# A change to a kernel

A Trainium2 kernel in Tile for eight cores. Each change is traced through the code before it is run; then its result is given, and at the end why.

## The inputs

From the reference program:

~~~python
D_MODEL = 1024
BATCH = 1
SEQ = 128
DEPTH = 2
DEC_BATCH = 1
DEC_SEQ = 512
PAST_LEN = 256
GRID_W = 64
HEAD_DIM = 64
N_Q_HEADS = 8
N_KV_HEADS = 2
GQA_GROUP = N_Q_HEADS // N_KV_HEADS
ATTN_WIDTH = N_Q_HEADS * HEAD_DIM
KV_WIDTH = N_KV_HEADS * HEAD_DIM
CONV_WIDTH = D_MODEL // 2
CONV_K = 3
POOL_WIDTH = D_MODEL // 2
POOL_WINDOWS = (2, 4, 8, 16)
POOL_GROUP = POOL_WIDTH // len(POOL_WINDOWS)
MIX_WIDTH = CONV_WIDTH + ATTN_WIDTH
EVEN_IN = 3 * CONV_WIDTH + ATTN_WIDTH + 2 * KV_WIDTH
ODD_IN = ATTN_WIDTH + 2 * KV_WIDTH + POOL_WIDTH
EVEN_SPLITS = (CONV_WIDTH, 2 * CONV_WIDTH, 3 * CONV_WIDTH, 3 * CONV_WIDTH + ATTN_WIDTH, 3 * CONV_WIDTH + ATTN_WIDTH + KV_WIDTH)
ODD_SPLITS = (ATTN_WIDTH, ATTN_WIDTH + KV_WIDTH, ATTN_WIDTH + 2 * KV_WIDTH)
Q_BLOCK = 128
WINDOW = 128
D_FF = 2816
N_EXPERTS = 8
TOP_K = 2
D_FF_EXPERT = 1024
ROPE_THETA = 10000.0
EPS = 1e-6
N_EVEN = (DEPTH + 1) // 2
N_ODD = DEPTH // 2
kernel_name = 'hybrid_flow_prefix_trunk'
~~~

The reference program's inputs, by name, type and shape, before any split over the cores:

~~~text
x_prompt: bfloat16 [1, 128, 1024]
x_sample: bfloat16 [1, 512, 1024]
cache_k: bfloat16 [1, 2, 2, 256, 64]
cache_v: bfloat16 [1, 2, 2, 256, 64]
c: bfloat16 [1, 1024]
c_ctx: bfloat16 [1024]
norm1: bfloat16 [2, 1024]
norm2: bfloat16 [2, 1024]
w_mod: bfloat16 [2, 1024, 6144]
b_mod: bfloat16 [2, 6144]
ev_w_in: bfloat16 [1, 1024, 2304]
ev_conv: bfloat16 [1, 3, 512]
ev_q_norm: bfloat16 [1, 64]
ev_k_norm: bfloat16 [1, 64]
ev_w_out: bfloat16 [1, 1024, 1024]
od_w_in: bfloat16 [1, 1024, 1280]
od_q_norm: bfloat16 [1, 64]
od_k_norm: bfloat16 [1, 64]
od_sink: bfloat16 [1, 8]
od_pool_w: bfloat16 [1, 4, 128, 128]
od_pool_scale: bfloat16 [1, 512]
od_w_out: bfloat16 [1, 1024, 1024]
ffn_w1: bfloat16 [1, 1024, 2816]
ffn_w3: bfloat16 [1, 1024, 2816]
ffn_w2: bfloat16 [1, 2816, 1024]
moe_router: bfloat16 [1, 1024, 8]
moe_router_b: bfloat16 [1, 8]
moe_w1: bfloat16 [1, 8, 1024, 1024]
moe_w3: bfloat16 [1, 8, 1024, 1024]
moe_w2: bfloat16 [1, 8, 1024, 1024]
~~~

## The kernel

This version passes the check below. Parts that the changes do not touch are left out, as marked.

~~~python
import numpy as np
import ml_dtypes
from concourse import mybir, bass
BF = mybir.dt.bfloat16
F32 = mybir.dt.float32
F16 = mybir.dt.float16
I32 = mybir.dt.int32
U32 = mybir.dt.uint32
AL = mybir.AluOpType
AF = mybir.ActivationFunctionType
AX = mybir.AxisListType
EPS = 1e-6
R8 = ("core_a", "core_b", "hbm")
NEG = -1e30
def input_shard_spec():
    return {
        "x_prompt": (None, None, R8),
        "x_sample": (None, None, R8),
        "cache_k": (None, None, "core_a", None, None),
        "cache_v": (None, None, "core_a", None, None),
        "norm1": (None, R8),
        "norm2": (None, R8),
# ... lines 23 to 35 left out
TAGS = {'zqk0': 'zqk', 'zqk1': 'zqk', 'zb0': 'zb', 'zb1': 'zb', 'zsq0': 'zsq', 'zsq1': 'zsq', 'rq0': 'rq', 'rq1': 'rq', 't10': 't1', 't11': 't1', 't20': 't2', 't21': 't2', 'qT0': 'qT', 'qT1': 'qT', 'dg0': 'dg', 'dg1': 'dg', 'pkv0': 'pkv', 'pkv1': 'pkv', 'pov0': 'pov', 'pov1': 'pov', 'pks0': 'pks', 'pks1': 'pks', 'pok0': 'pok', 'pok1': 'pok', 'rc0': 'rc', 'rc1': 'rc', 'tbkv0': 'tbkv', 'tbkv1': 'tbkv', 'rbca': 'b0', 'rbcb': 'b1', 'rbcc': 'b0', 'rbcd': 'b1', 'X0': 'xa', 'X2': 'xa', 'X1': 'xb', 'X3': 'xb', 'E00': 'e0', 'E01': 'e1', 'E02': 'e2', 'E03': 'e3', 'E10': 'e0', 'E11': 'e1', 'El0': 'e2', 'El1': 'e3', 'rbcf0': 'b1', 'rbcm0': 'b1', 'sq00': 'sq', 'sq01': 'sq', 'sq10': 'sq', 'sq11': 'sq'}
for _n in ('zqk0', 'zqk1', 'rq0', 'rq1', 'z1', 'z2', 'rc0', 'rc1', 'cvv', 'U', 't10', 't11', 't20', 't21', 'a32', 'fo'):
    TAGS[_n] = 'f'
for _i in range(3):
    TAGS[f'hf{_i}'] = f'hm{_i}'
for _i in range(4):
    TAGS[f'pay{_i}'] = 'pay'
TAGS['mp0'] = TAGS['mp1'] = TAGS['fb'] = 'mp'
TAGS['wo3'] = 'we3'
TAGS['wokv'] = 'wekv'
TAGS['gc'] = 'ga'
TAGS['zsq0'] = TAGS['zsq1'] = 'sq'
TAGS['dT'] = 'cgb'
TAGS['xd'] = 'bgb'
TAGS['tbv1'] = 'tbkv'
BUFS = {'f': 7, 'pay': 2}
def _constants():
    c = {}
    c["ident"] = np.eye(128)
    c["ones"] = np.ones((128, 128))
    blk = np.zeros((128, 128))
    blk[:64, :64] = 1.0 / 64
    blk[64:, 64:] = 1.0 / 64
    c["blk"] = blk
    rt = np.zeros((128, 128))
    for b in range(2):
        for a in range(2):
            for j in range(16):
                i0 = b * 64 + a * 32 + j
                i1 = i0 + 16
                rt[i1, i0] = -1.0
                rt[i0, i1] = 1.0
    c["rt"] = rt
    t = np.arange(512)
    inv = 10000.0 ** (-np.arange(16) / 16.0)
    pos = np.stack([t // 64, t % 64], 0)
    ang = np.zeros((64, 512))
    for a in range(2):
        for h in range(2):
            for j in range(16):
                ang[a * 32 + h * 16 + j] = pos[a] * inv[j]
    ang = np.concatenate([ang, ang], 0)
    c["cos"] = np.cos(ang)
    c["sin"] = np.sin(ang)
    i = np.arange(128)
    c["mprev"] = np.where(i[None, :] >= i[:, None], 0.0, NEG)
    c["mnext"] = np.where(i[None, :] <= i[:, None], 0.0, NEG)
    names = ["ident", "ones", "blk", "rt", "cos", "sin", "mprev", "mnext"]
    off, o = {}, 0
    for n in names:
        off[n] = (o, c[n].shape[1])
        o += c[n].shape[1]
    big = np.concatenate([c[n].astype(np.float16 if n in ("cos", "sin", "rt") else ml_dtypes.bfloat16).view(np.uint16) for n in names], 1)
    bands = np.zeros((4, 128, 11, 128))
    def band(n, w):
        m = np.zeros((n, n))
        for tt in range(n):
            lo = min(max(tt - w // 2, 0), n)
            hi = min(max(tt - w // 2 + w, 0), n)
            m[lo:hi, tt] = 1.0 / (hi - lo)
            m[tt, tt] -= 1.0
        return m
    blocks = []
    for tt in range(4):
        for ss in (tt - 1, tt, tt + 1):
            if 0 <= ss < 4:
                blocks.append((tt, ss))
    for g, w in enumerate((2, 4, 8, 16)):
        m = band(512, w)
        for bi, (tt, ss) in enumerate(blocks):
            bands[g, :, bi] = m[ss * 128:(ss + 1) * 128, tt * 128:(tt + 1) * 128]
        bands[g, :, 10] = band(128, w)
    bands = bands.astype(ml_dtypes.bfloat16)
    ids = np.tile(np.arange(8, dtype=np.float32)[:, None, None], (1, 128, 1))
    return big, off, bands, blocks, ids
def kernel(tc, ins, outs):
    nc = tc.nc
    V, S, T, P, Y = nc.vector, nc.scalar, nc.tensor, nc.gpsimd, nc.sync
    pid = nc.partition_id()
    G8 = [list(range(8))]
    big, off, bands, blocks, ids = _constants()
    big_d = nc.inline_tensor(big, name="cst_big")
    bands_d = nc.inline_tensor(bands, name="cst_bands")
    ids_d = nc.inline_tensor(ids, name="cst_ids")
    SEG = ((0, 512, 0), (512, 640, 1))
    with tc.sbuf_pool(name="sb", bufs=1) as sb, tc.psum_pool(name="ps", bufs=4) as psp:
        def tl(shape, dt, name):
            tag = TAGS.get(name, name)
            return sb.tile(list(shape), dt, name=name, tag=tag, bufs=BUFS.get(tag, 1))
        cnt = [0]
        def ps(dt=F32):
            cnt[0] += 1
            n = 1024 if dt == F32 else 2048
            return psp.tile([128, n], dt, tag="s2", name=f"ps{cnt[0]}")
# ... lines 130 to 143 left out
        SYNC = mybir.DependencyInfo(mybir.DependencyClass.Sync, mybir.DependencyReason.DATA)
        def ld(out, in_, eng=None):
            d = (eng or Y).dma_start(out=out, in_=in_)
            if gate[0] is not None:
                tc.add_manual_dep(d.ins, gate[0].ins.name, SYNC, reason="load after exchange")
            return d
# ... lines 150 to 152 left out
        wms = [sb.tile([128, 8, 6, 128], BF, tag="wm", name=f"wm{l}") for l in range(2)]
        def load_mod(l, a):
            ld(wms[l][:, :, a, :], ins["w_mod"][l].rearrange("(p k) (a c) -> p k a c", p=128, a=6)
               [:, :, a, bass.ds(pid * 128, 128)])
        load_mod(0, 1)
        load_mod(0, 0)
        cst = tl([128, big.shape[1]], mybir.dt.uint16, "cst")
        ld(cst[:, 0:512], big_d[:, 0:512], S)
        K = {n: cst[:, o:o + w].bitcast(F16 if n in ("cos", "sin", "rt") else BF) for n, (o, w) in off.items()}
# ... lines 162 to 176 left out
        wev = tl([128, 8, 64], BF, "wev")
# ... lines 178 to 182 left out
        gq = tl([128, 2], BF, "gq")
        ck = tl([128, 2, 2, 64], BF, "ck")
        cv = tl([128, 2, 2, 64], BF, "cv")
        cw = tl([64, 3], BF, "cw")
        kgb = tl([128, 2, 64], BF, "kgb")
        weo = tl([128, 8, 128], BF, "weo")
        wf = sb.tile([128, 8704], BF, tag="wbig", name="wf")
# ... lines 190 to 192 left out
        wo3 = tl([128, 8, 128], BF, "wo3")
        wot = tl([128, 8, 192], BF, "wot")
        wokv = tl([128, 8, 256], BF, "wokv")
        bnd = tl([128, 11, 128], BF, "bnd")
        poolw = tl([128, 64], BF, "poolw")
        psc = tl([64, 1], BF, "psc")
        snk = tl([128, 1], BF, "snk")
        woo = tl([128, 8, 128], BF, "woo")
        rw = tl([128, 8], BF, "rw")
        rb = tl([128, 8], BF, "rb")
        myid = tl([128, 1], F32, "myid")
        wx1 = tl([128, 8, 1024], BF, "wx1")
        wx3 = tl([128, 8, 1024], BF, "wx3")
        wx2 = sb.tile([128, 8, 1024], BF, tag="wbig", name="wx2")
        def load_pre():
            for l, (qn, kn) in enumerate((("ev_q_norm", "ev_k_norm"), ("od_q_norm", "od_k_norm"))):
                ld(gq[0:64, l:l + 1], ins[qn][0].unsqueeze(1), S)
                ld(gq[64:128, l:l + 1], ins[kn][0].unsqueeze(1), S)
            ld(cst[:, 512:], big_d[:, 512:], S)
            for l in range(2):
                ld(ck[:, l], ins["cache_k"][0, l, 0].rearrange("(j p) d -> p j d", p=128), S)
                ld(cv[:, l], ins["cache_v"][0, l, 0].rearrange("(j p) d -> p j d", p=128), S)
            ld(cw[:], ins["ev_conv"][0].rearrange("j c -> c j"), S)
        def load_g1():
            ld(we1[:, :, 0:64], evin[:, :, bass.ds(p64 + 512, 64)])
            ld(we2[:], evin[:, :, bass.ds(p64 + 1024, 64)])
            ld(we1[:, :, 64:128], evin[:, :, bass.ds(p64, 64)])
            eo = ins["ev_w_out"][0]
            ld(weo[0:64], eo[0:512, :].rearrange("(r p) c -> p r c", p=64))
            ld(weo[64:128], eo[512:1024, :].rearrange("(r p) c -> p r c", p=64))
            for a in range(2, 6):
                load_mod(0, a)
            ld(wekv[:], evin[:, :, 2048:2304])
            for l, kn in enumerate(("ev_k_norm", "od_k_norm")):
                ld(kgb[:, l], ins[kn][0].partition_broadcast(128))
            for k in range(0, 8, 4):
                ld(wf1[:, k:k + 4], ins["ffn_w1"][0].rearrange("(k p) c -> p k c", p=128)[:, k:k + 4])
                ld(wf3[:, k:k + 4], ins["ffn_w3"][0].rearrange("(k p) c -> p k c", p=128)[:, k:k + 4])
        def load_g2():
            ld(wf2[:, 0:2], ins["ffn_w2"][0, 0:256].rearrange("(k p) c -> p k c", p=128))
            ld(wf2[0:96, 2], ins["ffn_w2"][0, 256:352])
            for a in (1, 0, 2, 3, 4, 5):
                load_mod(1, a)
            ld(wo3[:, :, 0:64], odin[:, :, bass.ds(p64, 64)])
            ld(wo3[:, :, 64:128], odin[:, :, bass.ds(h64 + 512, 64)])
            ld(wot[:, :, 0:64], odin[:, :, bass.ds(h64 + 640, 64)])
            ld(wot[:, :, 64:192], odin[:, :, bass.ds((pid // 2) * 128 + 768, 128)])
            ld(bnd[:], bands_d[bass.ds(pid // 2, 1)].rearrange("o p b c -> p (o b) c"))
            ld(poolw[:], ins["od_pool_w"][0, 0])
            ld(psc[:], ins["od_pool_scale"][0].unsqueeze(1))
            ld(snk[:], ins["od_sink"][0].partition_broadcast(128))
            ld(rw[:], ins["moe_router"][0][bass.ds(pid * 128, 128), :])
            ld(rb[:], ins["moe_router_b"][0].partition_broadcast(128))
            ld(myid[:], ids_d[bass.ds(pid, 1)].rearrange("o p c -> p (o c)"))
        def load_g3():
            ld(wokv[:], odin[:, :, 512:768])
            oo = ins["od_w_out"][0]
            ld(woo[64:128], oo[0:512, :].rearrange("(r p) c -> p r c", p=64))
            ld(woo[0:64], oo[512:1024, :].rearrange("(r p) c -> p r c", p=64))
            for k in range(0, 8, 2):
                ld(wx1[:, k:k + 2], ins["moe_w1"][0, 0].rearrange("(k p) c -> p k c", p=128)[:, k:k + 2])
                ld(wx3[:, k:k + 2], ins["moe_w3"][0, 0].rearrange("(k p) c -> p k c", p=128)[:, k:k + 2])
            for k in range(0, 8, 2):
                ld(wx2[:, k:k + 2], ins["moe_w2"][0, 0].rearrange("(k p) c -> p k c", p=128)[:, k:k + 2])
        with tc.collective(replica_groups=G8, shared_outs=shared, sems=9) as cc:
            sems = list(cc.sems)
            def xchg(out, in_, i, **kw):
                inc = cc.remote_dma_broadcast_einops(out, in_, remote_sem=sems[i], **kw)
                cc.wait_inc(sems[i], inc, acquire=[out])
            cs = tl([128, 8, 2], BF, "cs")
            for i in range(2):
                S.activation(cs[:, :, i], cr[:, i], AF.Silu)
            pv = ps(BF)
            T.transpose(pv[:, 0:16], vr[:], ident[0:16, 0:16])
# ... lines 267 to 270 left out
            def do_mod(l, parts):
                pm = ps()
                for i, a in enumerate(parts):
                    for k in range(8):
                        T.matmul(pm[:, 2 * i:2 * i + 2], wms[l][:, k, a, :], cs[:, k, :], start=(k == 0), stop=(k == 7))
                a0, n = 6 * l + parts[0], len(parts)
                V.tensor_tensor(mod[:, a0:a0 + n, :], pm[:, 0:2 * n].rearrange("p (a c) -> p a c", c=2),
                                vt[:, a0:a0 + n].unsqueeze(2).to_broadcast([128, n, 2]), AL.add)
                for j, a in ((0, 1), (1, 4)):
                    if a in parts:
                        nn = vt[:, 12 + 2 * j + l:13 + 2 * j + l]
                        V.tensor_scalar(gsm[:, 2 * l + j, :], mod[:, 6 * l + a, :], 1.0, nn, AL.add, AL.mult)
            do_mod(0, [0, 1])
            X = [tl([128, 640], F32, f"X{i}") for i in range(4)]
            px = ps(BF)
            for t in range(5):
                T.transpose(px[:, t * 128:(t + 1) * 128], xt[:, t, :], ident)
            V.tensor_copy(X[0][:], px[:, 0:640])
            def gain_q(l):
                g = tl([128, 1], F32, f"gf{l}")
                V.tensor_copy(g[:], gq[:, l:l + 1])
                V.tensor_scalar_mul(g[0:64], g[0:64], 0.125)
                rtg = tl([128, 128], F16, f"rtg{l}")
                V.tensor_scalar_mul(rtg[:], K["rt"], g[:])
                cg = tl([128, 512], F16, f"cg{l}")
                V.tensor_scalar_mul(cg[:], K["cos"], g[:])
                return g, rtg, cg
            VT = [tl([128, 7, 65], F16, f"VT{l}") for l in range(2)]
            kT = [tl([65, 896], F16, f"kT{l}") for l in range(2)]
            gains = []
            cdg = tl([64, 3, 64], F16, "cdg")
            def setup_attn():
              gains.append(gain_q(0))
              gains.append(gain_q(1))
              cwf = tl([64, 3], F32, "cwf")
              P.tensor_copy(cwf[:], cw[:])
              for j in range(3):
                  P.tensor_scalar_mul(cdg[:, j], ident[0:64, 0:64], cwf[:, j:j + 1])
              for l in range(2):
                P.memset(VT[l][:, :, 64:65], 1.0)
                P.memset(kT[l][64:65, :], 1.0)
                P.tensor_copy(VT[l][:, 5:7, 0:64], cv[:, l])
                pk = ps(BF)
                for j in range(2):
                    T.transpose(pk[0:64, j * 128:(j + 1) * 128], ck[:, l, j, :], ident)
                V.tensor_copy(kT[l][0:64, 640:896], pk[0:64, 0:256])
            def make_A(xT, l, j, dst, si, pay):
                gs = gsm[:, 2 * l + j, :]
                sh = mod[:, 6 * l + 3 * j, :]
                for (a, b, c) in SEG:
                    S.activation(pay[:, a:b], xT[:, a:b], AF.Identity, scale=gs[:, c:c + 1])
                V.tensor_copy(pay[:, 640:642], sh)
                sq = tl([128, 640], BF, f"sq{l}{j}")
                V.tensor_tensor(sq[:], xT[:], xT[:], AL.mult)
                pq = ps()
                for t in range(5):
                    T.matmul(pq[:, t:t + 1], sq[:, t * 128:(t + 1) * 128], ones[:, 0:1], start=True, stop=True)
                V.tensor_copy(pay[:, 642:652].bitcast(F32), pq[:, 0:5])
                if j == 1 and l == 1:
                    a32 = tl([128, 640], F32, "a32")
                    for (a, b, c) in SEG:
                        V.tensor_scalar_mul(a32[:, a:b], xT[:, a:b], gs[:, c:c + 1])
                    rwf = tl([128, 8], F32, "rwf")
                    V.tensor_copy(rwf[:], rw[:])
                    pl = ps()
                    for t in range(5):
                        T.matmul(pl[:, t * 8:(t + 1) * 8], a32[:, t * 128:(t + 1) * 128], rwf[:], start=True, stop=True)
                    for c in range(2):
                        T.matmul(pl[:, 40 + 8 * c:48 + 8 * c], sh[:, c:c + 1].to_broadcast([128, 128]), rwf[:], start=True, stop=True)
                    V.tensor_copy(pay[:, 652:764].bitcast(F32), pl[:, 0:56])
                xchg(recv[dst].bitcast(mybir.dt.uint16), pay[:].bitcast(mybir.dt.uint16), si, repeat="R p f -> S p R f")
            def rsqrt(dst, x, n, name):
                y = tl([128, n], F32, "ny" + name)
                t_ = tl([128, n], F32, "nt" + name)
                V.tensor_scalar(y[:].bitcast(I32), x.bitcast(I32), -0.5, 1597463007.0, AL.mult, AL.add)
                for it in range(2):
                    V.tensor_tensor(t_[:], y[:], y[:], AL.mult)
                    V.scalar_tensor_tensor(t_[:], t_[:], -0.5, x, AL.mult, AL.mult)
                    V.scalar_tensor_tensor(dst if it == 1 else y[:], t_[:], 1.5, y[:], AL.add, AL.mult)
            def stats(g, name, n=5):
                st = tl([128, n], F32, "st" + name)
                gate[0] = V.tensor_reduce(st[:], g[:, :, 642:642 + 2 * n].bitcast(F32).rearrange("p r t -> p t r"), AX.X, AL.add)
                rs = tl([128, 5], F32, "rs" + name)
                x_ = tl([128, 5], F32, "sx" + name)
                V.tensor_scalar(x_[:], st[:, 0:5], 1.0 / 1024, EPS, AL.mult, AL.add)
                rsqrt(rs[:], x_[:], 5, name)
                r16 = tl([128, 5], F16, "rh" + name)
                V.tensor_copy(r16[:], rs[:])
                return st, rs, r16
            def bcast(r16, name):
                pr = ps()
                for t in range(5):
                    T.matmul(pr[:, t * 128:(t + 1) * 128], r16[:, t:t + 1].to_broadcast([128, 128]), ident, start=True, stop=True)
                rbc = tl([128, 640], F32, "rbc" + name)
                S.copy(rbc[:], pr[:, 0:640])
                return rbc
            def warm(src, n):
                p = ps()
                for i in range(n):
                    T.matmul(p[:, 0:512], src[:, 0:128], src[:, 0:512], start=True, stop=True)
            def proj(w, g, c0, m, nsh=2):
                p = ps()
                for k in range(8):
                    T.matmul(p[0:m, 0:512], w[:, k, c0:c0 + m], g[:, k, 0:512], start=(k == 0), stop=(k == 7))
                for k in range(8):
                    T.matmul(p[0:m, 512:640 + nsh], w[:, k, c0:c0 + m], g[:, k, 512:640 + nsh], start=(k == 0), stop=(k == 7))
                return p
            def biascol(p, m, name):
                b = tl([128, 2], F32, "bc" + name)
                S.copy(b[0:m], p[0:m, 640:642])
                return b
            def qk_prep(p, rbc, l):
                g, rtg, cg = gains[l]
                b = biascol(p, 128, f"qk{l}")
                z = tl([128, 640], F32, f"zqk{l}")
                V.tensor_tensor(z[:], p[:, 0:640], rbc[:], AL.mult)
                zb = tl([128, 640], F16, f"zb{l}")
                sq = tl([128, 640], BF, f"zsq{l}")
                for (a, bb, c) in SEG:
                    S.activation(sq[:, a:bb], z[:, a:bb], AF.Square, bias=b[:, c:c + 1])
                for (a, bb, c) in SEG:
                    S.activation(zb[:, a:bb], z[:, a:bb], AF.Identity, bias=b[:, c:c + 1])
                pn = ps()
                for t in range(5):
                    T.matmul(pn[:, 2 * t:2 * t + 2], sq[:, t * 128:(t + 1) * 128], blk[:, 0:65:64], start=True, stop=True)
                x_ = tl([128, 10], F32, f"qx{l}")
                V.tensor_scalar(x_[:], pn[:, 0:10], EPS, None, AL.add)
                r16 = tl([128, 5, 2], F16, f"qr{l}")
                rsqrt(r16[:].rearrange("p a b -> p (a b)"), x_[:], 10, f"q{l}")
                rq = ps()
                for t in range(5):
                    for hh in range(2):
                        T.matmul(rq[64 * hh:64 * hh + 64, t * 128:(t + 1) * 128], r16[:, t, hh:hh + 1].to_broadcast([128, 64]), ident, start=True, stop=True)
                prt = ps()
                T.matmul(prt[:, 0:512], rtg[:], zb[:, 0:512], start=True, stop=True)
                t1 = tl([128, 512], F32, f"t1{l}")
                P.tensor_tensor(t1[:], zb[:, 0:512], cg[:], AL.mult)
                t2 = tl([128, 512], F32, f"t2{l}")
                V.tensor_tensor(t2[:], prt[:, 0:512], K["sin"], AL.mult)
                V.tensor_tensor(t1[:], t1[:], t2[:], AL.add)
                qT = tl([65, 640], F16, f"qT{l}")
                V.tensor_tensor(kT[l][0:64, 0:512], t1[64:128], rq[64:128, 0:512], AL.mult)
                V.tensor_tensor(qT[0:64, 0:512], t1[0:64], rq[0:64, 0:512], AL.mult)
                V.scalar_tensor_tensor(kT[l][0:64, 512:640], zb[64:128, 512:640], g[64:128], rq[64:128, 512:640], AL.mult, AL.mult)
                V.scalar_tensor_tensor(qT[0:64, 512:640], zb[0:64, 512:640], g[0:64], rq[0:64, 512:640], AL.mult, AL.mult)
                return qT
            def tok_bias(g, w, n, name, conds=(0, 1)):
                p = ps()
                b = tl([128, len(conds), n], F32, "tb" + name)
                for i, c in enumerate(conds):
                    for k in range(8):
                        T.matmul(p[:, i * 512:i * 512 + n], g[:, k, 640 + c:641 + c].to_broadcast([128, 128]), w[:, k, :],
                                 start=(k == 0), stop=(k == 7))
                    S.copy(b[:, i], p[:, i * 512:i * 512 + n])
                return b
            def prompt_kv(g, wkv, rs, l):
                tb = tok_bias(g, wkv, 256, f"kv{l}", conds=(1,))
                p = ps()
                for k in range(8):
                    T.matmul(p[:, 0:256], g[:, k, 512:640], wkv[:, k, :], start=(k == 0), stop=(k == 7))
                z = tl([128, 256], F32, f"pkv{l}")
                V.scalar_tensor_tensor(z[:], p[:, 0:256], rs[:, 4:5], tb[:, 0], AL.mult, AL.add)
                ov = tl([128, 128], BF, f"pov{l}")
                V.tensor_copy(ov[:], z[:, 128:256])
                Y.dma_start(out=outs[3][0, l].rearrange("h t d -> t h d"), in_=ov[:].rearrange("p (h d) -> p h d", h=2))
                s2 = tl([128, 2, 64], F32, f"pks{l}")
                zk = z[:, 0:128].rearrange("p (h d) -> p h d", h=2)
                P.tensor_tensor(s2[:], zk, zk, AL.mult)
                r2 = tl([128, 2], F32, f"pkr{l}")
                V.tensor_reduce(r2[:], s2[:], AX.X, AL.add)
                V.tensor_scalar(r2[:], r2[:], 1.0 / 64, EPS, AL.mult, AL.add)
                r2b = tl([128, 2], F32, f"pkq{l}")
                rsqrt(r2b[:], r2[:], 2, f"p{l}")
                r2 = r2b
                ok = tl([128, 2, 64], BF, f"pok{l}")
                for h in range(2):
                    V.scalar_tensor_tensor(ok[:, h], z[:, h * 64:(h + 1) * 64], r2[:, h:h + 1], kgb[:, l], AL.mult, AL.mult)
                Y.dma_start(out=outs[2][0, l].rearrange("h t d -> t h d"), in_=ok[:])
            ACTE = AF.Exp
            def attn(l, qT, pay):
                k_ = kT[l]
                v_ = VT[l]
                odd = l == 1
                mxs = tl([128, 5], F16, f"mxs{l}")
                def qmax(qt):
                    p = ps()
                    lq = qT[0:64, qt * 128:(qt + 1) * 128]
                    if qt == 4:
                        n = 128
                        T.matmul(p[:, 0:128], lq, k_[0:64, 512:640], start=True, stop=True)
                    elif not odd:
                        n = 768
                        T.matmul(p[:, 0:512], lq, k_[0:64, 0:512], start=True, stop=True)
                        T.matmul(p[:, 512:768], lq, k_[0:64, 640:896], start=True, stop=True)
                    else:
                        n = 256
                        T.matmul(p[:, 0:256], lq, k_[0:64, 640:896], start=True, stop=True)
                        for kt in (qt - 1, qt, qt + 1):
                            if 0 <= kt < 4:
                                msk = {-1: "mprev", 0: None, 1: "mnext"}[kt - qt]
                                T.matmul(p[:, n:n + 128], lq, k_[0:64, kt * 128:(kt + 1) * 128], start=True, stop=msk is None)
                                if msk:
                                    T.matmul(p[:, n:n + 128], ident, K[msk], start=False, stop=True)
                                n += 128
                    V.tensor_reduce(mxs[:, qt:qt + 1], p[:, 0:n], AX.X, AL.max, negate=True)
                def qrow(a, b):
                    if odd:
                        V.tensor_scalar(mxs[:, a:b], mxs[:, a:b], nsk[:], None, AL.min)
                    p = ps()
                    for qt in range(a, b):
                        T.matmul(p[64:65, (qt - a) * 128:(qt - a + 1) * 128], mxs[:, qt:qt + 1], ident, start=True, stop=True)
                    S.copy(qT[64:65, a * 128:b * 128], p[64:65, 0:(b - a) * 128])
                ent = []
                def scores(keys, a, b, name):
                    w = (b - a) * 128
                    p = ps()
                    e = tl([128, len(keys) * w], F16, name)
                    for u, (kc, vs) in enumerate(keys):
                        T.matmul(p[:, u * w:(u + 1) * w], k_[:, kc:kc + 128], qT[:, a * 128:b * 128], start=True, stop=True)
                        ent.append((v_[:, vs, :], e, u * w, a, b - a))
                    n = len(keys) * w
                    S.activation(e[:, 0:n], p[:, 0:n], ACTE)
                loc = [(j * 128, j) for j in range(4)]
                ctx = [(640, 5), (768, 6)]
                qmax(0)
                qmax(1)
                qrow(0, 2)
                qmax(2)
                qmax(3)
                qmax(4)
                if not odd:
                    scores(loc, 0, 2, f"E{l}0")
                    scores(ctx, 0, 2, f"E{l}1")
                    qrow(2, 5)
                    scores(loc, 2, 4, f"E{l}2")
                    scores(ctx, 2, 4, f"E{l}3")
                else:
                    scores(ctx, 0, 2, f"E{l}0")
                    qrow(2, 5)
                    scores(ctx, 2, 4, f"E{l}1")
                    for kt in range(4):
# ... lines 512 to 514 left out
                        qs = slice(q0 * 128, q0 * 128 + w)
                        T.matmul(p[:, 0:w], k_[0:64, kt * 128:(kt + 1) * 128], qT[0:64, qs], start=True, stop=False)
                        for qt in range(q0, q1 + 1):
                            if qt != kt:
                                msk = "mnext" if qt == kt - 1 else "mprev"
                                T.matmul(p[:, (qt - q0) * 128:(qt - q0 + 1) * 128], K[msk], ident, start=False, stop=False)
                        T.matmul(p[:, 0:w], k_[64:65, 0:128], qT[64:65, qs], start=False, stop=True)
                        e = tl([128, 384], F16, f"El{kt}")
                        S.activation(e[:, 0:w], p[:, 0:w], ACTE)
                        ent.append((v_[:, kt, :], e, 0, q0, q1 - q0 + 1))
                scores([(512, 4)], 4, 5, f"Ep{l}")
                po = ps()
                for qt in range(5):
                    mine = [x for x in ent if x[3] <= qt < x[3] + x[4]]
                    for i, (vv, e, co, q0, nq) in enumerate(mine):
                        c0 = co + (qt - q0) * 128
                        T.matmul(po[:, qt * 65:(qt + 1) * 65], e[:, c0:c0 + 128], vv, start=(i == 0), stop=(i == len(mine) - 1))
                pov = po[:, 0:325].rearrange("p (t d) -> p t d", t=5)
                den = tl([128, 5], F32, f"den{l}")
                if odd:
                    V.tensor_scalar(den[:], mxs[:], snkf[:], None, AL.add)
                    S.activation(den[:], den[:], ACTE)
                    V.tensor_tensor(den[:], den[:], pov[:, :, 64], AL.add)
                    V.reciprocal(den[:], den[:])
                else:
                    V.reciprocal(den[:], pov[:, :, 64])
                oT = tl([128, 5, 64], BF, f"oT{l}")
                V.tensor_tensor(oT[:], pov[:, :, 0:64], den[:].unsqueeze(2).to_broadcast([128, 5, 64]), AL.mult)
                pt_ = ps(BF)
                for qt in range(5):
                    T.transpose(pt_[0:64, qt * 128:(qt + 1) * 128], oT[:, qt, :], ident)
                V.tensor_copy(pay[64:128, 0:640], pt_[0:64, 0:640])
            def out_proj(w, mx_, xo, xn, g1):
                p = ps()
                for r in range(8):
                    T.matmul(p[:, 0:512], w[:, r, :], mx_[:, r, 0:512], start=(r == 0), stop=(r == 7))
                for r in range(8):
                    T.matmul(p[:, 512:640], w[:, r, :], mx_[:, r, 512:640], start=(r == 0), stop=(r == 7))
                for (a, b, c) in SEG:
                    V.scalar_tensor_tensor(xn[:, a:b], p[:, a:b], g1[:, c:c + 1], xo[:, a:b], AL.mult, AL.add)
            pay0 = tl([128, 652], F16, "pay0")
            make_A(X[0], 0, 0, "ga", 0, pay0)
            load_pre()
            ga = recv["ga"]
            warm(pay0, 10)
            st, rs, r16 = stats(ga, "a")
            load_g1()
            setup_attn()
            p3 = proj(we3, ga, 0, 128)
            rbc = bcast(r16, "a")
            qT0 = qk_prep(p3, rbc, 0)
            tb = tok_bias(ga, wev, 64, "v0")
            pvv = ps()
            for t in range(5):
                for k in range(8):
                    T.matmul(pvv[:, t * 64:(t + 1) * 64], ga[:, k, t * 128:(t + 1) * 128], wev[:, k, :], start=(k == 0), stop=(k == 7))
            for t in range(5):
                V.scalar_tensor_tensor(VT[0][:, t, 0:64], pvv[:, t * 64:(t + 1) * 64], rs[:, t:t + 1], tb[:, int(t == 4)], AL.mult, AL.add)
            mp0 = tl([128, 640], BF, "mp0")
            p1 = proj(we1, ga, 0, 128)
            b1 = biascol(p1, 128, "c1")
            z1 = tl([128, 640], F32, "z1")
            V.tensor_tensor(z1[:], p1[:, 0:640], rbc[:], AL.mult)
            p2 = proj(we2, ga, 0, 64)
            b2 = biascol(p2, 64, "c2")
            z2 = tl([64, 640], F32, "z2")
            V.tensor_tensor(z2[:], p2[0:64, 0:640], rbc[0:64], AL.mult)
            cgb = tl([64, 640], BF, "cgb")
            bgb = tl([64, 640], BF, "bgb")
            for (a, b, c) in SEG:
                S.activation(cgb[:, a:b], z1[0:64, a:b], AF.Identity, bias=b1[0:64, c:c + 1])
                S.activation(bgb[:, a:b], z1[64:128, a:b], AF.Identity, bias=b1[64:128, c:c + 1])
            U = tl([64, 644], F16, "U")
            P.memset(U[:], 0.0)
            for (a, b, c) in SEG:
                V.scalar_tensor_tensor(U[:, a + 1 + 2 * c:b + 1 + 2 * c], z2[:, a:b], b2[0:64, c:c + 1], cgb[:, a:b], AL.add, AL.mult)
            pc = ps()
            for (a, b, c) in SEG:
                for j in range(3):
                    T.matmul(pc[0:64, a:b], cdg[:, j], U[:, a + 2 * c + j:b + 2 * c + j], start=(j == 0), stop=(j == 2))
            V.tensor_tensor(mp0[0:64, :], pc[0:64, 0:640], bgb[:], AL.mult)
            attn(0, qT0, mp0)
            xchg(recv["mx"], mp0[:], 1, repeat="R p f -> S p R f")
            do_mod(0, [2, 3, 4, 5])
            rs_a = rs
            out_proj(weo, recv["mx"], X[0], X[1], mod[:, 2, :])
            pay1 = tl([128, 652], F16, "pay1")
            make_A(X[1], 0, 1, "gb", 2, pay1)
            gb = recv["gb"]
            prompt_kv(ga, wekv, rs_a, 0)
            st, rs, r16 = stats(gb, "b")
            load_g2()
            rb_ = [None]
            def gated(g, wA, wB, c0, m, rbc, hid, name):
                pa = proj(wA, g, c0, m)
                if rbc[0] is None:
                    rbc[0] = bcast(r16, name)
                rbc = rbc[0]
                ba = biascol(pa, m, "a" + name)
                za = sb.tile([128, 640], F32, tag="f", name="za" + name, bufs=7)
                V.tensor_tensor(za[0:m], pa[0:m, 0:640], rbc[0:m], AL.mult)
                for (a, b, c) in SEG:
                    S.activation(za[0:m, a:b], za[0:m, a:b], AF.Silu, bias=ba[0:m, c:c + 1])
                pb = proj(wB, g, c0, m)
                bb_ = biascol(pb, m, "b" + name)
                zb_ = sb.tile([128, 640], F32, tag="f", name="zbb" + name, bufs=7)
                V.tensor_tensor(zb_[0:m], pb[0:m, 0:640], rbc[0:m], AL.mult)
                for (a, b, c) in SEG:
                    V.scalar_tensor_tensor(hid[0:m, a:b], zb_[0:m, a:b], bb_[0:m, c:c + 1], za[0:m, a:b], AL.add, AL.mult)
            hf = [tl([128, 640], BF, f"hf{i}") for i in range(3)]
            ms = (128, 128, 96)
            for i in range(3):
                gated(gb, wf1, wf3, 128 * i, ms[i], rb_, hf[i], f"f{i}")
            snd = rxC[:].rearrange("p (s f) -> p s f", s=8)
            for s in range(8):
                p = ps()
                for (a, b) in ((0, 512), (512, 640)):
                    for kt in range(3):
                        T.matmul(p[:, a:b], wf2[0:ms[kt], kt, s * 128:(s + 1) * 128], hf[kt][0:ms[kt], a:b], start=(kt == 0), stop=(kt == 2))
                if s % 2:
                    S.copy(snd[:, s], p[:, 0:640])
                else:
                    V.tensor_copy(snd[:, s], p[:, 0:640])
            xchg(recv["fr"], snd, 3, rearrange="R p S f -> S p R f")
            do_mod(1, [0, 1, 2, 3, 4, 5])
            def rsum(r):
                p = ps()
                for (a, b) in ((0, 512), (512, 640)):
                    for k in range(8):
                        T.matmul(p[:, a:b], ident, r[:, k, a:b], start=(k == 0), stop=(k == 7))
                return p
            p = rsum(recv["fr"])
            for (a, b, c) in SEG:
                V.scalar_tensor_tensor(X[2][:, a:b], p[:, a:b], mod[:, 5, c:c + 1], X[1][:, a:b], AL.mult, AL.add)
            snkf = tl([128, 1], F32, "snkf")
            V.tensor_copy(snkf[:], snk[:])
            nsk = tl([128, 1], F32, "nsk")
            V.tensor_scalar(nsk[:], snk[:], -1.0, None, AL.mult)
            pscf = tl([64, 1], F32, "pscf")
            V.tensor_copy(pscf[:], psc[:])
            pay2 = tl([128, 652], F16, "pay2")
            make_A(X[2], 1, 0, "gc", 4, pay2)
            gc_ = recv["gc"]
            warm(pay2, 10)
            st, rs, r16 = stats(gc_, "c")
            load_g3()
            p3 = proj(wo3, gc_, 0, 128)
            rbc = bcast(r16, "c")
            qT1 = qk_prep(p3, rbc, 1)
            tb = tok_bias(gc_, wot, 192, "v1")
            xd = tl([128, 5, 128], BF, "xd")
            for t in range(5):
                pt = ps()
                for k in range(8):
                    T.matmul(pt[:, 0:192], gc_[:, k, t * 128:(t + 1) * 128], wot[:, k, :], start=(k == 0), stop=(k == 7))
                V.scalar_tensor_tensor(VT[1][:, t, 0:64], pt[:, 0:64], rs[:, t:t + 1], tb[:, int(t == 4), 0:64], AL.mult, AL.add)
                V.scalar_tensor_tensor(xd[:, t], pt[:, 64:192], rs[:, t:t + 1], tb[:, int(t == 4), 64:192], AL.mult, AL.add)
            pd = ps()
            for bi, (tt, ss) in enumerate(blocks):
                fs = [b_[1] for b_ in blocks if b_[0] == tt]
                T.matmul(pd[:, tt * 128:(tt + 1) * 128], xd[:, ss, :], bnd[:, bi, :], start=(ss == fs[0]), stop=(ss == fs[-1]))
            T.matmul(pd[:, 512:640], xd[:, 4, :], bnd[:, 10, :], start=True, stop=True)
            dT = tl([128, 640], BF, "dT")
            S.copy(dT[:], pd[:, 0:640])
            py = ps()
            T.matmul(py[0:64, 0:512], poolw[:], dT[:, 0:512], start=True, stop=True)
            T.matmul(py[0:64, 512:640], poolw[:], dT[:, 512:640], start=True, stop=True)
            mp1 = tl([128, 640], BF, "mp1")
            S.activation(mp1[0:64, :], py[0:64, 0:640], AF.Copy, scale=pscf[:])
            attn(1, qT1, mp1)
            xchg(recv["mo"], mp1[:], 5, repeat="R p f -> S p R f")
            rs_c = rs
            out_proj(woo, recv["mo"], X[2], X[3], mod[:, 8, :])
            pay3 = tl([128, 764], F16, "pay3")
            make_A(X[3], 1, 1, "gd", 6, pay3)
            gd = recv["gd"]
            prompt_kv(gc_, wokv, rs_c, 1)
            st, rs, r16 = stats(gd, "d", 61)
            rb_ = [None]
            lg = tl([128, 5, 8], F32, "lg")
            rbf = tl([128, 2, 8], F32, "rbf")
            V.tensor_tensor(rbf[:], st[:, 45:61].rearrange("p (c e) -> p c e", c=2), rb[:].unsqueeze(1).to_broadcast([128, 2, 8]), AL.add)
            m8 = tl([128, 5, 8], F32, "m8")
            i8 = tl([128, 5, 8], U32, "i8")
            for t in range(5):
                V.scalar_tensor_tensor(lg[:, t], st[:, 5 + 8 * t:13 + 8 * t], rs[:, t:t + 1], rbf[:, int(t == 4)], AL.mult, AL.add)
                V.max(m8[:, t], lg[:, t])
                V.max_index(i8[:, t], m8[:, t], lg[:, t])
# ... lines 703 to 706 left out
            ex = tl([128, 5], F32, "ex")
            S.activation(ex[:], gd2[:], AF.Exp)
            g1v = tl([128, 5], F32, "g1v")
            V.tensor_scalar(g1v[:], ex[:], 1.0, None, AL.add)
            V.reciprocal(g1v[:], g1v[:])
            V.tensor_tensor(ex[:], ex[:], g1v[:], AL.mult)
# ... lines 713 to 732 left out
            hmt = sb.tile([128, 8, 640], BF, tag="wm", name="hmt")
# ... lines 734 to 756 left out
~~~

## The check

Each version is built for the chip and then run in the instruction-level simulator with its race detector on. The run must end, and the outputs must be finite and agree with the reference within bounds. A version can fail by a data race, a semaphore race, a deadlock, NaN or inf, wrong values, a read of memory that it has not written, or a refusal by the build. The simulator fills memory that was never written with NaN and refuses most reads of bytes that still belong to an earlier tile. Tile gives a tile its slot at its first write; tiles of one tag take their slots in the order in which the code first writes them, while other ready work may be reordered; a deadlock over slots is found when the kernel is built.

## Change 1, to the kernel above

~~~diff
--- before.py
+++ after.py
@@ -48,6 +48,7 @@
 TAGS['dT'] = 'cgb'
 TAGS['xd'] = 'bgb'
 TAGS['tbv1'] = 'tbkv'
+TAGS['vt0'] = TAGS['vt1'] = 'vtm'
 BUFS = {'f': 7, 'pay': 2}
 def _constants():
     c = {}
@@ -205,14 +206,14 @@
         wx3 = tl([128, 8, 1024], BF, "wx3")
         wx2 = sb.tile([128, 8, 1024], BF, tag="wbig", name="wx2")
         def load_pre():
+            ld(cst[:, 512:], big_d[:, 512:])
+            for l in range(2):
+                ld(ck[:, l], ins["cache_k"][0, l, 0].rearrange("(j p) d -> p j d", p=128))
+                ld(cv[:, l], ins["cache_v"][0, l, 0].rearrange("(j p) d -> p j d", p=128))
             for l, (qn, kn) in enumerate((("ev_q_norm", "ev_k_norm"), ("od_q_norm", "od_k_norm"))):
-                ld(gq[0:64, l:l + 1], ins[qn][0].unsqueeze(1), S)
-                ld(gq[64:128, l:l + 1], ins[kn][0].unsqueeze(1), S)
-            ld(cst[:, 512:], big_d[:, 512:], S)
-            for l in range(2):
-                ld(ck[:, l], ins["cache_k"][0, l, 0].rearrange("(j p) d -> p j d", p=128), S)
-                ld(cv[:, l], ins["cache_v"][0, l, 0].rearrange("(j p) d -> p j d", p=128), S)
-            ld(cw[:], ins["ev_conv"][0].rearrange("j c -> c j"), S)
+                ld(gq[0:64, l:l + 1], ins[qn][0].unsqueeze(1))
+                ld(gq[64:128, l:l + 1], ins[kn][0].unsqueeze(1))
+            ld(cw[:], ins["ev_conv"][0].rearrange("j c -> c j"))
         def load_g1():
             ld(we1[:, :, 0:64], evin[:, :, bass.ds(p64 + 512, 64)])
             ld(we2[:], evin[:, :, bass.ds(p64 + 1024, 64)])
@@ -254,6 +255,7 @@
                 ld(wx3[:, k:k + 2], ins["moe_w3"][0, 0].rearrange("(k p) c -> p k c", p=128)[:, k:k + 2])
             for k in range(0, 8, 2):
                 ld(wx2[:, k:k + 2], ins["moe_w2"][0, 0].rearrange("(k p) c -> p k c", p=128)[:, k:k + 2])
+        load_pre()
         with tc.collective(replica_groups=G8, shared_outs=shared, sems=9) as cc:
             sems = list(cc.sems)
             def xchg(out, in_, i, **kw):
@@ -280,6 +282,8 @@
                     if a in parts:
                         nn = vt[:, 12 + 2 * j + l:13 + 2 * j + l]
                         V.tensor_scalar(gsm[:, 2 * l + j, :], mod[:, 6 * l + a, :], 1.0, nn, AL.add, AL.mult)
+            dmy = tl([128, 1], F32, "dmy")
+            S.activation(dmy[:], cs[:, 0, 0:1], AF.Exp)
             do_mod(0, [0, 1])
             X = [tl([128, 640], F32, f"X{i}") for i in range(4)]
             px = ps(BF)
@@ -379,8 +383,7 @@
                 b = tl([128, 2], F32, "bc" + name)
                 S.copy(b[0:m], p[0:m, 640:642])
                 return b
-            def qk_prep(p, rbc, l):
-                g, rtg, cg = gains[l]
+            def qk_a(p, rbc, l):
                 b = biascol(p, 128, f"qk{l}")
                 z = tl([128, 640], F32, f"zqk{l}")
                 V.tensor_tensor(z[:], p[:, 0:640], rbc[:], AL.mult)
@@ -390,6 +393,9 @@
                     S.activation(sq[:, a:bb], z[:, a:bb], AF.Square, bias=b[:, c:c + 1])
                 for (a, bb, c) in SEG:
                     S.activation(zb[:, a:bb], z[:, a:bb], AF.Identity, bias=b[:, c:c + 1])
+                return zb, sq
+            def qk_b(zb, sq, l):
+                g, rtg, cg = gains[l]
                 pn = ps()
                 for t in range(5):
                     T.matmul(pn[:, 2 * t:2 * t + 2], sq[:, t * 128:(t + 1) * 128], blk[:, 0:65:64], start=True, stop=True)
@@ -397,14 +403,17 @@
                 V.tensor_scalar(x_[:], pn[:, 0:10], EPS, None, AL.add)
                 r16 = tl([128, 5, 2], F16, f"qr{l}")
                 rsqrt(r16[:].rearrange("p a b -> p (a b)"), x_[:], 10, f"q{l}")
+                prt = ps()
+                T.matmul(prt[:, 0:512], rtg[:], zb[:, 0:512], start=True, stop=True)
+                t1 = tl([128, 512], F32, f"t1{l}")
+                P.tensor_tensor(t1[:], zb[:, 0:512], cg[:], AL.mult)
+                return r16, prt, t1
+            def qk_c(zb, r16, prt, t1, l):
+                g, rtg, cg = gains[l]
                 rq = ps()
                 for t in range(5):
                     for hh in range(2):
                         T.matmul(rq[64 * hh:64 * hh + 64, t * 128:(t + 1) * 128], r16[:, t, hh:hh + 1].to_broadcast([128, 64]), ident, start=True, stop=True)
-                prt = ps()
-                T.matmul(prt[:, 0:512], rtg[:], zb[:, 0:512], start=True, stop=True)
-                t1 = tl([128, 512], F32, f"t1{l}")
-                P.tensor_tensor(t1[:], zb[:, 0:512], cg[:], AL.mult)
                 t2 = tl([128, 512], F32, f"t2{l}")
                 V.tensor_tensor(t2[:], prt[:, 0:512], K["sin"], AL.mult)
                 V.tensor_tensor(t1[:], t1[:], t2[:], AL.add)
@@ -447,7 +456,7 @@
                     V.scalar_tensor_tensor(ok[:, h], z[:, h * 64:(h + 1) * 64], r2[:, h:h + 1], kgb[:, l], AL.mult, AL.mult)
                 Y.dma_start(out=outs[2][0, l].rearrange("h t d -> t h d"), in_=ok[:])
             ACTE = AF.Exp
-            def attn(l, qT, pay):
+            def attn(l, qT, pay, mid, late):
                 k_ = kT[l]
                 v_ = VT[l]
                 odd = l == 1
@@ -498,6 +507,7 @@
                 qmax(2)
                 qmax(3)
                 qmax(4)
+                mid()
                 if not odd:
                     scores(loc, 0, 2, f"E{l}0")
                     scores(ctx, 0, 2, f"E{l}1")
@@ -523,6 +533,7 @@
                         S.activation(e[:, 0:w], p[:, 0:w], ACTE)
                         ent.append((v_[:, kt, :], e, 0, q0, q1 - q0 + 1))
                 scores([(512, 4)], 4, 5, f"Ep{l}")
+                late()
                 po = ps()
                 for qt in range(5):
                     mine = [x for x in ent if x[3] <= qt < x[3] + x[4]]
@@ -554,7 +565,6 @@
                     V.scalar_tensor_tensor(xn[:, a:b], p[:, a:b], g1[:, c:c + 1], xo[:, a:b], AL.mult, AL.add)
             pay0 = tl([128, 652], F16, "pay0")
             make_A(X[0], 0, 0, "ga", 0, pay0)
-            load_pre()
             ga = recv["ga"]
             warm(pay0, 10)
             st, rs, r16 = stats(ga, "a")
@@ -562,46 +572,60 @@
             setup_attn()
             p3 = proj(we3, ga, 0, 128)
             rbc = bcast(r16, "a")
-            qT0 = qk_prep(p3, rbc, 0)
-            tb = tok_bias(ga, wev, 64, "v0")
-            pvv = ps()
-            for t in range(5):
-                for k in range(8):
-                    T.matmul(pvv[:, t * 64:(t + 1) * 64], ga[:, k, t * 128:(t + 1) * 128], wev[:, k, :], start=(k == 0), stop=(k == 7))
-            for t in range(5):
-                V.scalar_tensor_tensor(VT[0][:, t, 0:64], pvv[:, t * 64:(t + 1) * 64], rs[:, t:t + 1], tb[:, int(t == 4)], AL.mult, AL.add)
-            mp0 = tl([128, 640], BF, "mp0")
+            zb, sq = qk_a(p3, rbc, 0)
             p1 = proj(we1, ga, 0, 128)
             b1 = biascol(p1, 128, "c1")
             z1 = tl([128, 640], F32, "z1")
             V.tensor_tensor(z1[:], p1[:, 0:640], rbc[:], AL.mult)
+            r16q, prt, t1 = qk_b(zb, sq, 0)
+            cgb = tl([64, 640], BF, "cgb")
+            bgb = tl([64, 640], BF, "bgb")
+            pvv = ps()
+            def vmm(t):
+                for k in range(8):
+                    T.matmul(pvv[:, t * 64:(t + 1) * 64], ga[:, k, t * 128:(t + 1) * 128], wev[:, k, :], start=(k == 0), stop=(k == 7))
+            for t in range(4):
+                vmm(t)
+            qT0 = qk_c(zb, r16q, prt, t1, 0)
+            vmm(4)
+            vtmp = tl([128, 5, 192], F16, "vt0")
+            for t in range(5):
+                S.activation(vtmp[:, t, 0:64], pvv[:, t * 64:(t + 1) * 64], AF.Copy, scale=rs[:, t:t + 1])
+            for (a, b, c) in SEG:
+                S.activation(cgb[:, a:b], z1[0:64, a:b], AF.Identity, bias=b1[0:64, c:c + 1])
+            for (a, b, c) in SEG:
+                S.activation(bgb[:, a:b], z1[64:128, a:b], AF.Identity, bias=b1[64:128, c:c + 1])
+            tb = tok_bias(ga, wev, 64, "v0")
+            P.tensor_tensor(VT[0][:, 0:4, 0:64], vtmp[:, 0:4, 0:64], tb[:, 0:1].to_broadcast([128, 4, 64]), AL.add)
+            P.tensor_tensor(VT[0][:, 4, 0:64], vtmp[:, 4, 0:64], tb[:, 1], AL.add)
             p2 = proj(we2, ga, 0, 64)
             b2 = biascol(p2, 64, "c2")
-            z2 = tl([64, 640], F32, "z2")
-            V.tensor_tensor(z2[:], p2[0:64, 0:640], rbc[0:64], AL.mult)
-            cgb = tl([64, 640], BF, "cgb")
-            bgb = tl([64, 640], BF, "bgb")
-            for (a, b, c) in SEG:
-                S.activation(cgb[:, a:b], z1[0:64, a:b], AF.Identity, bias=b1[0:64, c:c + 1])
-                S.activation(bgb[:, a:b], z1[64:128, a:b], AF.Identity, bias=b1[64:128, c:c + 1])
+            mp0 = tl([128, 640], BF, "mp0")
             U = tl([64, 644], F16, "U")
-            P.memset(U[:], 0.0)
-            for (a, b, c) in SEG:
-                V.scalar_tensor_tensor(U[:, a + 1 + 2 * c:b + 1 + 2 * c], z2[:, a:b], b2[0:64, c:c + 1], cgb[:, a:b], AL.add, AL.mult)
-            pc = ps()
-            for (a, b, c) in SEG:
-                for j in range(3):
-                    T.matmul(pc[0:64, a:b], cdg[:, j], U[:, a + 2 * c + j:b + 2 * c + j], start=(j == 0), stop=(j == 2))
-            V.tensor_tensor(mp0[0:64, :], pc[0:64, 0:640], bgb[:], AL.mult)
-            attn(0, qT0, mp0)
+            for a in (0, 513, 643):
+                P.memset(U[:, a:a + (2 if a == 513 else 1)], 0.0)
+            def mid0():
+                z2 = tl([64, 640], F32, "z2")
+                V.tensor_tensor(z2[:], p2[0:64, 0:640], rbc[0:64], AL.mult)
+                for (a, b, c) in SEG:
+                    V.scalar_tensor_tensor(U[:, a + 1 + 2 * c:b + 1 + 2 * c], z2[:, a:b], b2[0:64, c:c + 1], cgb[:, a:b], AL.add, AL.mult)
+            def late0():
+                pc = ps()
+                for (a, b, c) in SEG:
+                    for j in range(3):
+                        T.matmul(pc[0:64, a:b], cdg[:, j], U[:, a + 2 * c + j:b + 2 * c + j], start=(j == 0), stop=(j == 2))
+                V.tensor_tensor(mp0[0:64, :], pc[0:64, 0:640], bgb[:], AL.mult)
+            attn(0, qT0, mp0, mid0, late0)
             xchg(recv["mx"], mp0[:], 1, repeat="R p f -> S p R f")
             do_mod(0, [2, 3, 4, 5])
+            warm(mp0, 10)
             rs_a = rs
             out_proj(weo, recv["mx"], X[0], X[1], mod[:, 2, :])
             pay1 = tl([128, 652], F16, "pay1")
             make_A(X[1], 0, 1, "gb", 2, pay1)
             gb = recv["gb"]
             prompt_kv(ga, wekv, rs_a, 0)
+            warm(pay1, 6)
             st, rs, r16 = stats(gb, "b")
             load_g2()
             rb_ = [None]
@@ -637,6 +661,7 @@
                     V.tensor_copy(snd[:, s], p[:, 0:640])
             xchg(recv["fr"], snd, 3, rearrange="R p S f -> S p R f")
             do_mod(1, [0, 1, 2, 3, 4, 5])
+            warm(hf[1], 12)
             def rsum(r):
                 p = ps()
                 for (a, b) in ((0, 512), (512, 640)):
@@ -660,35 +685,49 @@
             load_g3()
             p3 = proj(wo3, gc_, 0, 128)
             rbc = bcast(r16, "c")
-            qT1 = qk_prep(p3, rbc, 1)
-            tb = tok_bias(gc_, wot, 192, "v1")
+            zb, sq = qk_a(p3, rbc, 1)
+            vtmp = tl([128, 5, 192], F16, "vt1")
             xd = tl([128, 5, 128], BF, "xd")
-            for t in range(5):
+            def tmm(t):
                 pt = ps()
                 for k in range(8):
                     T.matmul(pt[:, 0:192], gc_[:, k, t * 128:(t + 1) * 128], wot[:, k, :], start=(k == 0), stop=(k == 7))
-                V.scalar_tensor_tensor(VT[1][:, t, 0:64], pt[:, 0:64], rs[:, t:t + 1], tb[:, int(t == 4), 0:64], AL.mult, AL.add)
-                V.scalar_tensor_tensor(xd[:, t], pt[:, 64:192], rs[:, t:t + 1], tb[:, int(t == 4), 64:192], AL.mult, AL.add)
-            pd = ps()
-            for bi, (tt, ss) in enumerate(blocks):
-                fs = [b_[1] for b_ in blocks if b_[0] == tt]
-                T.matmul(pd[:, tt * 128:(tt + 1) * 128], xd[:, ss, :], bnd[:, bi, :], start=(ss == fs[0]), stop=(ss == fs[-1]))
-            T.matmul(pd[:, 512:640], xd[:, 4, :], bnd[:, 10, :], start=True, stop=True)
+                S.activation(vtmp[:, t], pt[:, 0:192], AF.Copy, scale=rs[:, t:t + 1])
+            for t in range(3):
+                tmm(t)
+            r16q, prt, t1 = qk_b(zb, sq, 1)
+            for t in range(3, 5):
+                tmm(t)
+            qT1 = qk_c(zb, r16q, prt, t1, 1)
+            tb = tok_bias(gc_, wot, 192, "v1")
+            for o, ap in ((slice(64, 192), xd[:]), (slice(0, 64), VT[1][:, 0:5, 0:64])):
+                n = o.stop - o.start
+                P.tensor_tensor(ap[:, 0:4], vtmp[:, 0:4, o], tb[:, 0:1, o].to_broadcast([128, 4, n]), AL.add)
+                P.tensor_tensor(ap[:, 4], vtmp[:, 4, o], tb[:, 1, o], AL.add)
+            mp1 = tl([128, 640], BF, "mp1")
             dT = tl([128, 640], BF, "dT")
-            S.copy(dT[:], pd[:, 0:640])
-            py = ps()
-            T.matmul(py[0:64, 0:512], poolw[:], dT[:, 0:512], start=True, stop=True)
-            T.matmul(py[0:64, 512:640], poolw[:], dT[:, 512:640], start=True, stop=True)
-            mp1 = tl([128, 640], BF, "mp1")
-            S.activation(mp1[0:64, :], py[0:64, 0:640], AF.Copy, scale=pscf[:])
-            attn(1, qT1, mp1)
+            def mid1():
+                pd = ps()
+                for bi, (tt, ss) in enumerate(blocks):
+                    fs = [b_[1] for b_ in blocks if b_[0] == tt]
+                    T.matmul(pd[:, tt * 128:(tt + 1) * 128], xd[:, ss, :], bnd[:, bi, :], start=(ss == fs[0]), stop=(ss == fs[-1]))
+                T.matmul(pd[:, 512:640], xd[:, 4, :], bnd[:, 10, :], start=True, stop=True)
+                V.tensor_copy(dT[:], pd[:, 0:640])
+            def late1():
+                py = ps()
+                T.matmul(py[0:64, 0:512], poolw[:], dT[:, 0:512], start=True, stop=True)
+                T.matmul(py[0:64, 512:640], poolw[:], dT[:, 512:640], start=True, stop=True)
+                S.activation(mp1[0:64, :], py[0:64, 0:640], AF.Copy, scale=pscf[:])
+            attn(1, qT1, mp1, mid1, late1)
             xchg(recv["mo"], mp1[:], 5, repeat="R p f -> S p R f")
             rs_c = rs
+            warm(mp1, 10)
             out_proj(woo, recv["mo"], X[2], X[3], mod[:, 8, :])
             pay3 = tl([128, 764], F16, "pay3")
             make_A(X[3], 1, 1, "gd", 6, pay3)
             gd = recv["gd"]
             prompt_kv(gc_, wokv, rs_c, 1)
+            warm(pay3, 6)
             st, rs, r16 = stats(gd, "d", 61)
             rb_ = [None]
             lg = tl([128, 5, 8], F32, "lg")
~~~

### Trace

1. The hunks in order.
- `TAGS`: `vt0` and `vt1` share tag `vtm`.
- `load_pre`: reordered, moved from queue S to Y, and called before `tc.collective`.
- `dmy`: one Exp into a new [128,1] tile.
- `qk_prep`: split into `qk_a`, `qk_b`, `qk_c`; `prt` and `t1` now precede `rq`.
- `attn`: gains `mid()` after `qmax(4)` and `late()` before `po`.
- Layer 0: V goes through `vtmp` and GpSimd adds; `z1` and `p1` move earlier; `U` is zeroed at four columns; z2 and U go into `mid0`, the convolution into `late0`.
- `warm` calls are added on `mp0`, `pay1`, `hf[1]`, `mp1`, `pay3`.
- Layer 1: `tmm`, GpSimd adds, `mid1`, `late1`.

2. Can the earlier `load_pre` write into something live, or lose a gate? Its targets `gq`, `cst`, `ck`, `cv`, `cw` have no alias in the printed `TAGS`. All are created above the call. At the old place, before `stats(ga, "a")`, none of the printed stages had set `gate[0]` either. `cst[:, 512:]` is disjoint from the first load. Readers are `setup_attn`, `qk_b` and later, all after the loads in code, so Tile orders them.

3. `dmy` reads `cs[:, 0, 0:1]`, written by both Silu calls over `cs[:, :, i]`. Column i=0 of k=0 is written. The output is F32 in SBUF and nothing reads it. This closes.

4. Does the split keep every operand? `qk_a` returns `zb, sq`; `qk_b` fetches `g, rtg, cg` and returns `r16, prt, t1`; `qk_c` refetches `g` and uses `zb`, `r16`, `prt`, `t1`. At kernel level the caller writes `r16q`, so the `r16` that `gated` reads as a free variable stays the one from `stats`. `sq0` uses tag `sq` (one slot): `sq00` is finished with by its matmuls in `make_A`, and the next `sq` tile is `sq01` in the second `make_A`, after `pn`. Values are unchanged, because `prt` and `rq` are independent.

5. Can four PSUM slots deadlock? Each `ps` tile takes one of four. In layer 0, p3 ends in `qk_a`, p1 ends at `z1`, and pn ends at `x_`. Then prt, pvv (vmm 0 to 3) and rq are live together: three. `rq` and `prt` end in `qk_c`, and `pvv` ends with the five activations before `tok_bias`. `p2` stays live into `attn`, where qmax(0), qmax(1), qrow and qmax(2..4) take the other three slots in turn, each freed by its own V or S read. `mid0` then frees p2, before the scores. None of those reads depends on p2. In layer 1, prt is live across tmm(3), tmm(4) and rq; each `pt` is freed by its activation, so the peak stays within four. `mid1` and `late1` each hold one. No cycle arises.

6. Does `vmm(4)`, issued later with start, damage columns of vmm(0..3)? All five live in columns 0:320 of one bank. The Trainium skill's PSUM page says that `first_mm` clears bits, not data, over the bank. Groups 0 to 3 are complete by then, since matmuls run in order on TensorE, so their sums stay. The activations that read the bank come after vmm(4) in code.

7. The `f` tag has seven slots. First writes in order: zqk0 (V), z1 (V), t10 (P), t20 (V), U (P memset), z2 (V). Six tiles, so none waits on a later one. Later `za` tiles wait on zqk0 and the like, whose readers precede them. In layer 1 the order starts zqk1, t11, t21.

8. Is all of `U` written? Memsets cover 0, 513:515 and 643. The `mid0` writes are a+1+2c: 1:513 for c=0, and 515:643 for c=1. Together they make 0:644. The convolution reads 0:512, 1:513, 2:514, then 514:642, 515:643, 516:644. Zeros at 0, 513, 514 and 643 are the same padding as before.

9. GpSimd adds: are the operands legal? `vtmp` and `tb` are SBUF tiles, so no PSUM is touched. `tb[:, 0:1]` is [128,1,64], widened to [128,4,64], matching `vtmp[:, 0:4, 0:64]` and `VT[0][:, 0:4, 0:64]`. Slot 4 uses `tb[:, 1]`, the condition that `int(t == 4)` selected. In layer 1 `o` is 64:192 into xd, then 0:64 into VT[1]; widths are 128 and 64. For vt0 only columns 0:64 are written and only those read; vt1 is written over all 192. The rounding added is one F16 step before an F16 or BF16 result, small beside the existing BF16 weights.

10. Shared tags. `vt1` waits for vt0's two adds, long done. `xd` follows `bgb` (last read in `late0`) and `dT` follows `cgb` (last read in `mid0`); both layer 1 tiles are first written after those reads. `tbv1` precedes `tbkv1` in tag `tbkv` and follows `tbkv0`. `mp1` follows `mp0`, whose last printed read is warm(mp0), earlier in code.

11. Late binding of closures: `mid0` reads `rbc`, `p2`, `b2` and runs inside `attn(0, ...)`, before `rbc` is rebound by "c". `late0` sees `mp0`, already bound. `mid1` and `late1` also run inside their `attn` call. `mid1` uses V to copy pd[:, 0:640]; its two banks are read after all matmuls. The left-out part of `attn` contains the odd score loop's opening lines; the calls to `mid` and `late` lie outside it.

12. Do the `warm` calls read unwritten bytes? mp0 and mp1 get rows 0:64 from `late` and 64:128 from the end of `attn`, columns 0:640. pay1 and pay3 are filled over 0:640 by the SEG activations. hf[1] has ms=128, so all rows are written. Only columns 0:512 are read. Tags `pay` (two slots) and `hm1` merely hold a little longer, in `pay` with the readers earlier in code than the next owner.

13. Space: `vtm` adds 1920 bytes per partition, `dmy` a few. Tiles in the omitted lines prevent a total; the growth is small.

14. The riskiest new access is the convolution's read of `U` after the narrow memsets; the column cover in step 8 closes it. The PSUM hold of `p2` is next, closed by step 5. With no fault found in the printed lines, the forecast is a pass, with residual doubt about space.

Verdict before the run: it passes the check (chance of passing: 84 in 100).

### Result

The version passed the check.

## Why change 1 passed

A near version read memory that it had not written, or went out of bounds:

~~~text
concourse.bass_interp.WorkerFailure: Worker process crashed during simulation: 1 (exit code 1), 2 (exit code 1), 3 (exit code 1), 4 (exit code 1), 5 (exit code 1), 6 (exit code 1), 7 (exit code 1), 8 (exit code 1)
Worker 1 raised RuntimeError: Attempt to read data for sbuf tensor hf2_779 (id: 120) accessed memory that's partially uninitialized
(The other workers' errors are in this exception's `raised`, and on stderr.)
~~~

From that version to this one:

~~~diff
--- before.py
+++ after.py
@@ -662,5 +662,5 @@
             xchg(recv["fr"], snd, 3, rearrange="R p S f -> S p R f")
             do_mod(1, [0, 1, 2, 3, 4, 5])
-            warm(hf[2], 12)
+            warm(hf[1], 12)
             def rsum(r):
                 p = ps()
~~~

`warm` takes no row bound. It feeds `src[:, 0:128]` and `src[:, 0:512]` to matmul, so all 128 rows of its source must hold written bytes, although nothing reads its PSUM result.

Of the added calls, the one on an `hf` tile is the easiest to get wrong. `ms = (128, 128, 96)`, and `gated` writes only `hid[0:m, a:b]`. `hf[1]` therefore gets rows 0:128 and columns 0:640 before `warm(hf[1], 12)` reads columns 0:512. `hf[2]` gets rows 0:96 only.

The near version differs in that one argument. `warm(hf[2], 12)` read rows 96:128, which `gated` never writes. The message names that tile: `hf2_779 ... accessed memory that's partially uninitialized`. The other reader, the `wf2` loop, cuts the tile with `hf[kt][0:ms[kt], a:b]`, which stays inside the 96 rows. The read in `warm` is thus the only printed one that reaches them.

The other `warm` sources are whole. `pay1` and `pay3` are filled over columns 0:640 by the `SEG` activations. `mp0` and `mp1` get rows 0:64 from `late` and rows 64:128 from the end of `attn`.

The deciding rule, that a plain matmul's read of unwritten SBUF bytes stops the run, comes from the stated check and the message. The row counts come from the code.

On a chip. No chip run of this version is shown, and a pass in the simulator leaves that open.

The trace in hindsight. Step 12 decided it: it checked each `warm` source by rows and columns and found `hf[1]` whole because its `ms` is 128. Step 14 ranked the narrow memsets of `U` above it; that cover also recounts correctly.

Step 2, `qk_b` as a reader of what `load_pre` loads: false as printed; it uses the derived `rtg` and `cg`, and `blk`, which the order of `names` puts in the first 512 columns of `cst`. The next reader after `setup_attn` is `qk_c`, by `K["sin"]`, so the ordering still holds.

Step 3, "written by both Silu calls": false, `cs[:, 0, 0:1]` is written only by the call with i=0, which still suffices.

Step 4, "`sq0` uses tag `sq`": false, the tile is `zsq0`.

The space doubt of steps 13 and 14 is settled for this build, as is the slot order of steps 5, 7 and 10. Step 13 rested on left-out lines for its total.

To carry over. When a clock-warming matmul that takes whole partitions is pointed at an existing tile, check that every row and column it reads was written, above all for the last, shorter tile of a split such as 128, 128, 96.
